# A change to a kernel

A Trainium2 kernel in raw Bass. Each change is traced through the code before it is run; then its result is given, and at the end why.

## The inputs

From the reference program:

~~~python
D_MODEL = 1024
BATCH = 1
SEQ = 512
DEPTH = 2
GRID_W = 64
CTX_LEN = 256
N_MIXERS = 2
N_GLA_LAYERS = (DEPTH + 1) // 2
N_MLA_LAYERS = DEPTH // 2
EPS = 1e-6
GLA_HEADS = 4
GLA_DK = D_MODEL // 2 // GLA_HEADS
GLA_DV = D_MODEL // GLA_HEADS
GLA_GATE_RANK = 16
GLA_GATE_NORMALIZER = 16.0
GLA_CHUNK = 64
GLA_IN = 2 * GLA_HEADS * GLA_DK + 2 * GLA_HEADS * GLA_DV
MLA_HEADS = 8
MLA_NOPE = 128
MLA_ROPE = 64
MLA_QK = MLA_NOPE + MLA_ROPE
MLA_V = 128
MLA_Q_RANK = 384
MLA_KV_RANK = 256
MLA_DOWN = MLA_Q_RANK + MLA_KV_RANK + MLA_ROPE
ROPE_THETA = 10000.0
ROPE_FREQS = MLA_ROPE // 4
Q_BLOCK = 128
D_FF = 2816
CONV_W = 3
CHUNK = 64
HEAD_DIM = 64
H_A = 8
LEFT_CHUNKS = 8
REL_MAX = 256
H_B = 4
H_C = 8
H_IDX = 4
D_IDX = 64
TOPK_MAX = 256
H_X = 4
MEM_LEN = 256
D_FF_2 = -(-8 * D_MODEL // (3 * 256)) * 256
QB = 128
W_A = H_A * HEAD_DIM
W_B = H_B * 2 * HEAD_DIM
W_C = H_C * HEAD_DIM
N_IN = 3 * W_A + 3 * W_B + 3 * W_C + H_IDX * D_IDX + D_IDX + H_IDX + 3 * D_MODEL
def setup_inputs(seed=0):
    out = dict(first_inputs(seed))
    for name, value in second_inputs(seed + 1).items():
        if name != "x":
            out[name + "_2"] = value
    return out
def setup_inputs(seed=0):
    import zlib
    import numpy as np
    out = dict(_drawn_inputs(seed))
    spreads = {}
    factors = {'gla_gate_b': 3.245,
     'gla_out_norm': 3.416,
     'mla_q_lora_norm': 8.0,
     'mla_kv_lora_norm': 3.79,
     'mla_q_norm': 8.0,
     'mla_k_norm': 8.0,
     'ffn_conv_b': 3.058,
     'norm_cross_2': 6.989,
     'mem_norm_2': 4.821}
    for name, (base, spread) in spreads.items():
        noise = np.random.default_rng([zlib.crc32(name.encode()), seed]).standard_normal(out[name].shape)
        drawn = base * np.exp(spread * noise) if base else spread * noise
        out[name] = __import__('jax').numpy.asarray(drawn.astype(out[name].dtype))
    for name, factor in factors.items():
        out[name] = (out[name] * factor).astype(out[name].dtype)
    return out
~~~

## The kernel

This version passes the check below. Parts that the changes do not touch are left out, as marked.

~~~python
import math
from contextlib import ExitStack
import numpy as np
import concourse.bass as bass
from concourse import mybir
F32 = mybir.dt.float32
F32R = mybir.dt.float32r
ALU = mybir.AluOpType
ACT = mybir.ActivationFunctionType
AXX = mybir.AxisListType.X
P = 128
D = 1024
DT = D // P
CTX, SEQ = 256, 512
# ... lines 15 to 23 left out
GLA_H, GLA_DK, GLA_DV, GLA_C = 4, 128, 256, 64
# ... lines 25 to 27 left out
HD = 64
# ... lines 29 to 32 left out
STAGE = 14756
# ... lines 34 to 47 left out
def shape_constants():
# ... lines 49 to 54 left out
    for name, half in (("perm_axial", 16), ("perm_half", 32)):
        first = (i // half) % 2 == 0
# ... lines 57 to 78 left out
        self.at = {}
        self.bank = {}
        self.chunk = {}
def build(nc, io, counts):
    known = counts.known
    ctx = ExitStack()
    with ctx:
# ... lines 86 to 96 left out
        eps = sb("eps", [P, 1])
# ... lines 98 to 103 left out
        HALF = DT * TOK
        WHOLE = 2 * HALF + STAGE
        shared = sb("shared", [P, WHOLE])
        base = nc.lookup_mloc(shared).addr
        def overlay(name, shape, dtype, at_word):
            return nc.alloc_sbuf_tensor_at(name, shape, dtype, offset=base + 4 * at_word)
# ... lines 110 to 126 left out
        def mat(name):
            return mats[:, MATS.index(name), :]
# ... lines 129 to 146 left out
        pe_done = ctx.enter_context(nc.semaphore("pe_done"))
        act_done = ctx.enter_context(nc.semaphore("act_done"))
        dve_done = ctx.enter_context(nc.semaphore("dve_done"))
# ... lines 150 to 158 left out
        def mark(e, *keys):
            counts.n[e] = counts.n.get(e, 0) + 1
            for k in keys:
                counts.at.setdefault(k, {})[e] = counts.n[e]
            return 1
        def at(key, e=None):
            if known is None:
                return 1
            if e is None:
                (n,) = known.at[key].values()
                return n
            return known.at[key].get(e, 0)
# ... lines 171 to 191 left out
        def piece(key, parts, split=False):
            plan.append((key, parts, split))
        def pieces(key, w, a, b, split=False, width=256):
            for i, c0 in enumerate(range(a, b, width)):
                piece((key, i), [(0, cols(w, c0, min(c0 + width, b)))], split)
        def weights_list():
# ... lines 198 to 214 left out
            def ffn(tag, up, down, extra):
# ... lines 216 to 220 left out
                def downs(g):
                    rows = down[128 * group(g)[0]:128 * (group(g)[-1] + 1), :]
# ... lines 223 to 272 left out
        for i, (key, parts, split) in enumerate(plan):
# ... lines 274 to 303 left out
        def slot_rest_dve(key):
            hi, lo = slot_parts(key)
# ... lines 306 to 331 left out
        def split_weights(key, half=None):
# ... lines 333 to 359 left out
        def take(key, bank=None):
            if bank is None:
                bank = turn[0] % 6
                turn[0] += 1
            counts.bank[key] = bank
            if bank_user[bank] is not None:
                if by_act := at(("free", bank_user[bank]), "act"):
                    nc.tensor.wait_ge(act_done, by_act)
                if by_dve := at(("free", bank_user[bank]), "dve"):
                    nc.tensor.wait_ge(dve_done, by_dve)
            bank_user[bank] = key
            return ps[:, bank, :]
        def bank_of(key):
            return ps[:, known.bank[key] if known else 0, :]
# ... lines 374 to 386 left out
        def norm_pe(items, bank=None):
            for key, src, sq, dst, mean, gains, shifts, r in items:
                n = src[0].shape[-1]
                k = src[0].shape[0]
                out = take(("ms", key), bank)[0:k, 0:n]
                for i in range(len(src)):
                    nc.tensor.wait_ge(act_done, at(("sq", key, i)))
                    m = nc.tensor.matmul(out, mean[0:k, 0:k], sq[i], start=(i == 0), stop=(i == len(src) - 1))
                m.then_inc(pe_done, mark("pe", ("ms", key)))
# ... lines 396 to 407 left out
        def squares_act(item):
            key, src, sq = item[0:3]
            for i in range(len(src)):
                nc.scalar.activation(sq[i], src[i], ACT.Square).then_inc(act_done, mark("act", ("sq", key, i)))
        def rstd_act(items, j, shift=True):
            key, src, sq, dst, mean, gains, shifts, r = items[j]
# ... lines 414 to 418 left out
            nc.scalar.wait_ge(pe_done, at(("ms", key)))
            nc.scalar.activation(r, bank_of(("ms", key))[0:k, 0:n], ACT.Ln, bias=eps[0:k, :]).then_inc(act_done, mark("act", ("ln", key), ("free", ("ms", key))))
            nc.scalar.wait_ge(act_done, at(("ln", key)))
            nc.scalar.activation(r, r, ACT.Exp, scale=-0.5).then_inc(act_done, mark("act", ("rstd", key)))
# ... lines 423 to 426 left out
        def shift_act(key, dst, shifts):
            if shifts is None:
                return
            for i in range(len(dst)):
                nc.scalar.wait_ge(dve_done, at(("scaled", key, i)))
                nc.scalar.activation(dst[i], dst[i], ACT.Identity, bias=shifts[i]).then_inc(act_done, mark("act", ("normed", key)))
        def norm_dve(items):
            for key, src, sq, dst, mean, gains, shifts, r in items:
                nc.vector.wait_ge(act_done, at(("rstd", key)))
                for i in range(len(src)):
                    m = nc.vector.scalar_tensor_tensor(dst[i], src[i], gains[i], r, ALU.mult, ALU.mult)
                    m.then_inc(dve_done, mark("dve", ("scaled", key, i), *([("normed", key)] if shifts is None else [])))
# ... lines 439 to 486 left out
        def square_act(spec, i):
            key, groups, gains, shifts = spec
# ... lines 489 to 498 left out
        def square_sum_dve(spec, i):
            if i < 0 or not summed_squares(spec)[i] or raw(spec):
                return
            key, groups, gains, shifts = spec
# ... lines 503 to 513 left out
        def raw_act(spec, n):
            key, groups, gains, shifts = spec
            nc.scalar.wait_ge(dve_done, at(("res", key, n, CTX)))
            nc.scalar.activation(MH[:, n, :], X[:, n, CTX:TOK], ACT.Identity, scale=gains(n, 0)).then_inc(
                act_done, mark("act", ("raw_high", key, n)))
        def raw_dve(spec, n):
            key, groups, gains, shifts = spec
            nc.vector.wait_ge(act_done, at(("raw_high", key, n)))
            nc.vector.scalar_tensor_tensor(ML[:, n, :], X[:, n, CTX:TOK], gains(n, 0), MH[:, n, :].bitcast(F32),
                                           ALU.mult, ALU.subtract).then_inc(dve_done, mark("dve", ("raw_low", key, n)))
# ... lines 524 to 537 left out
        def raw_scaled_dve(spec, dst, out, done):
            nc.vector.wait_ge(pe_done, at(out))
            nc.vector.tensor_tensor(dst, bank_of(out), norm_buffers(spec)[1][:, CTX:TOK], ALU.mult).then_inc(
                dve_done, mark("dve", ("free", out), done))
        def mean_pe(spec, i):
            key, groups, gains, shifts = spec
# ... lines 544 to 551 left out
            for t0, tn in token_parts(spec, u0, un):
                bank = 7 if t0 == groups[-1][0] else 6
                first = min(j for j in range(len(tiles)) if (t0, tn) in token_parts(spec, *tiles[j][1:]) and own_product(spec, j))
# ... lines 555 to 559 left out
        def hr_act(spec, t0, tn):
# ... lines 561 to 563 left out
            nc.scalar.activation(r, bank_of(("hms", key, t0))[:, 0:tn], ACT.Ln, bias=eps[:, :]).then_inc(
                act_done, mark("act", ("hln", key, t0), ("free", ("hms", key, t0))))
            nc.scalar.wait_ge(act_done, at(("hln", key, t0)))
            nc.scalar.activation(r, r, ACT.Exp, scale=-0.5).then_inc(act_done, mark("act", ("hr", key, t0)))
        def hnorm_act(spec, between=lambda i: None):
            key, groups, gains, shifts = spec
            if raw(spec):
                split_act(after(first_piece(spec)))
            for t0, tn in reversed(groups):
                hr_act(spec, t0, tn)
                for i, (k, u0, un) in enumerate(norm_tiles(groups)):
                    if u0 == t0:
# ... lines 576 to 578 left out
                        nc.scalar.activation(hs(k, t0, tn, groups is MAIN)[0], norm_buffers(spec)[0][:, i % 3, 0:tn], ACT.Identity,
                                             bias=shifts(k, 0 if t0 else 1) if shifts else 0.0).then_inc(
# ... lines 581 to 588 left out
        def hnorm_dve(spec, between=lambda i: None):
            key, groups, gains, shifts = spec
# ... lines 591 to 627 left out
        def first_mms3(spec, tiles):
            key, groups, gains, shifts = spec
# ... lines 630 to 656 left out
        def ada_pe(l, c, bank=None):
# ... lines 658 to 666 left out
        def ada_turn_pe(l, c, bank=None):
# ... lines 668 to 672 left out
        def ada_act(l, c):
# ... lines 674 to 677 left out
            nc.scalar.copy(ada_rows[:, c % 2, 0:P], bank_of(("ada", l, c))[:, 0:P]).then_inc(
# ... lines 679 to 694 left out
        def residual_pe(key, act_in, groups, spec, chunks=None, passes=None):
# ... lines 696 to 730 left out
        def residual_dve(key, groups, g, spec, early=()):
# ... lines 732 to 781 left out
        def stage_load(key, pairs):
            for dst, src in pairs:
                nc.gpsimd.dma_start(dst, src).then_inc(stage_loaded, 16)
# ... lines 785 to 789 left out
        def start_act():
# ... lines 791 to 796 left out
            for (key, src, sq, *_rest) in norms["n0"]:
                for k in range(DT):
                    nc.scalar.activation(sq[k], src[k], ACT.Square).then_inc(act_done, mark("act", ("sq", key, k)))
# ... lines 800 to 816 left out
        def input_round_act(part, ks):
            key, src, sq, dst, mean, gains, shifts, r = norms["n0"][part]
            for k in ks:
                nc.scalar.wait_ge(dve_done, at(("mod", 0, k // 4)))
                nc.scalar.wait_ge(dve_done, at(("scaled", key, k)))
                nc.scalar.activation(input_high(part, k), dst[k], ACT.Identity, bias=shifts[k]).then_inc(
                    act_done, mark("act", ("in_rounded", part, k)))
        def input_rest_dve(part, ks):
            key, src, sq, dst, mean, gains, shifts, r = norms["n0"][part]
            for k in ks:
                nc.vector.wait_ge(act_done, at(("in_rounded", part, k)))
                nc.vector.scalar_tensor_tensor(input_low(part, k), dst[k], shifts[k], input_high(part, k).bitcast(F32),
                                               ALU.add, ALU.subtract).then_inc(dve_done, mark("dve", ("in_split", part, k)))
# ... lines 830 to 833 left out
        def gate_w1_rest_dve():
            b = gla_buf()
            nc.vector.wait_ge(act_done, at(("w1_rounded",)))
            nc.vector.tensor_tensor(b["w1_lo"], b["w1"], b["w1_hi"].bitcast(F32), ALU.subtract).then_inc(
                dve_done, mark("dve", ("w1_split",)))
        def first_means_pe(part):
            key, src, sq, dst, mean, gains, shifts, r = part
            out = take(("ms", key))[:, 0:r.shape[1]]
            nc.tensor.wait_ge(dve_done, at(("sq_sum", key)))
            for k in (5, 6, 7):
                nc.tensor.wait_ge(act_done, at(("sq", key, k)))
                m = nc.tensor.matmul(out, mean, sq[k], start=(k == 5), stop=(k == 7))
            m.then_inc(pe_done, mark("pe", ("ms", key)))
# ... lines 847 to 856 left out
        def start_dve():
            nc.vector.memset(eps[:, :], EPS).then_inc(dve_done, mark("dve", ("eps",)))
# ... lines 859 to 862 left out
            for key, src, sq, *_rest in (ctx_part, main_part):
                for k in range(1, 6):
                    nc.vector.wait_ge(act_done, at(("sq", key, k)))
                    if k > 1:
                        nc.vector.wait_ge(dve_done, at(("sq_sum", key, k - 1)))
                    nc.vector.tensor_tensor(sq[k], sq[k], sq[k - 1], ALU.add).then_inc(
# ... lines 869 to 928 left out
        def gla_z_act():
            for t0, tn in reversed(ALL):
                nc.scalar.wait_ge(pe_done, at(("z", t0)))
                nc.scalar.copy(gb["z"][0:48, t0:t0 + tn], bank_of(("z", t0))[0:48, 0:tn]).then_inc(
# ... lines 933 to 997 left out
        def proj_act(h, what, i):
# ... lines 999 to 1002 left out
            elif what in ("q", "k"):
# ... lines 1004 to 1009 left out
                nc.scalar.activation(buf[:, t0:t0 + tn], bank_of((what, h, t0))[:, 0:tn], ACT.Identity,
                                     scale=GLA_DK ** -0.5 if what == "q" else 1.0).then_inc(
                                         act_done, mark("act", (what + "s", h), ("free", (what, h, t0))))
            elif what == "abs":
                t0, tn = ALL[i]
                for d in range(2):
# ... lines 1016 to 1018 left out
                    nc.scalar.activation(gb["E", d][:, t0:t0 + tn], bank_of(("g", h, d, t0))[:, 0:tn], ACT.Abs,
                                         bias=v("gate_b", 4 * d + h)).then_inc(
                                             act_done, mark("act", ("abs", h, d), ("abs_part", h, i), ("free", ("g", h, d, t0))))
            elif what == "soft":
                E = gb["E", i]
                nc.scalar.wait_ge(act_done, at(("abs", h, i)))
                nc.scalar.activation(E, E, ACT.Exp, scale=-1.0).then_inc(act_done, mark("act", ("eabs", h, i)))
                nc.scalar.wait_ge(act_done, at(("eabs", h, i)))
                nc.scalar.activation(E, E, ACT.Ln, bias=1.0).then_inc(act_done, mark("act", ("softplus", h, i)))
            elif what == "E1":
                nc.scalar.wait_ge(dve_done, at(("B", h, i)))
                nc.scalar.activation(gb["E", i], gb["B", i, p], ACT.Exp, scale=1.0 / GATE_NORM).then_inc(
                    act_done, mark("act", ("E1", h, i)))
            elif what == "E2":
                nc.scalar.wait_ge(dve_done, at(("QD", h, i)))
                nc.scalar.activation(gb["E", i], gb["B", i, p], ACT.Exp, scale=-1.0 / GATE_NORM).then_inc(
                    act_done, mark("act", ("E2", h, i)))
            elif what == "E3":
                nc.scalar.wait_ge(dve_done, at(("rest", h, i)))
                nc.scalar.activation(gb["E", i], gb["E", i], ACT.Exp, scale=1.0 / GATE_NORM).then_inc(
                    act_done, mark("act", ("E3", h, i)))
            elif what == "v":
# ... lines 1041 to 1043 left out
                nc.scalar.copy(gb["V", p][:, i, :], bank_of(("v", h, i))[:, 0:256]).then_inc(
# ... lines 1045 to 1047 left out
            else:
                for half in range(2):
                    nc.scalar.wait_ge(pe_done, at(("kt", h, i, half)))
                    nc.scalar.copy(gb["KT", i, p][:, 3 * half:3 * half + 3, :],
                                   bank_of(("kt", h, i, half))[:, 0:384].rearrange("p (t c) -> p t c", c=P)).then_inc(
# ... lines 1053 to 1056 left out
        def proj_dve(h, what, i):
# ... lines 1058 to 1071 left out
            elif what == "B":
# ... lines 1073 to 1075 left out
                nc.vector.tensor_tensor(G, G, E, ALU.subtract).then_inc(dve_done, mark("dve", ("G", h, i)))
# ... lines 1077 to 1084 left out
            elif what == "KI":
# ... lines 1086 to 1091 left out
                nc.vector.tensor_tensor(chunks(E), bl, chunks(B), ALU.subtract).then_inc(dve_done, mark("dve", ("rest", h, i)))
# ... lines 1093 to 1136 left out
        def mask_gla_dve(h, s):
            for d in range(2):
# ... lines 1139 to 1143 left out
                nc.vector.tensor_tensor(gb["A", d][:, s % 2, :], bank_of(("a", h, s))[:, 128 * d:128 * d + 128],
                                        mat(("mask_fwd", "mask_bwd")[d]), ALU.mult).then_inc(
                                            dve_done, mark("dve", ("A", h, s, d), ("free", ("a", h, s))))
        def state_gla_dve(h, s):
# ... lines 1148 to 1153 left out
            for i in range(2):
                for d in range(2):
# ... lines 1156 to 1158 left out
                    if n < 11:
# ... lines 1160 to 1165 left out
                        nc.vector.scalar_tensor_tensor(
                            gb["S", d][:, (n + 1) % 3, :], gb["S", d][:, n % 3, :], gb["EL", d, p][:, c:c + 1],
                            bank_of(("kv", h, s, c % 2))[:, 256 * d:256 * d + 256], ALU.mult, ALU.add).then_inc(
# ... lines 1169 to 1188 left out
                nc.scalar.activation(gb["SQ"][:, j % 2, :], head_tile(h, t), ACT.Square, scale=1.0 / 16.0,
                                     accum_out=gb["MS"][:, 0, h, t:t + 1]).then_inc(
                                         act_done, mark("act", ("hm", h), ("hsq_dump", h, j)))
        def head_rstd_act(h):
            r = gb["MS"][:, 1, h, 0:6]
            nc.scalar.wait_ge(act_done, at(("hm", h)))
            nc.scalar.activation(r, gb["MS"][:, 0, h, 0:6], ACT.Ln, bias=eps[:, :]).then_inc(act_done, mark("act", ("hln", h)))
            nc.scalar.wait_ge(act_done, at(("hln", h)))
            nc.scalar.activation(r, r, ACT.Exp, scale=-0.5).then_inc(act_done, mark("act", ("hr", h)))
# ... lines 1198 to 1227 left out
        def after_r(n):
# ... lines 1229 to 1237 left out
        def gla_y_rest_dve(h):
            for n in (2 * h, 2 * h + 1):
                nc.vector.wait_ge(act_done, at(("gy_rounded", n)))
                nc.vector.tensor_tensor(Y_LO[:, n, :], Y[:, n, CTX:TOK], Y_HI[:, n, :].bitcast(F32), ALU.subtract).then_inc(
                    dve_done, mark("dve", ("gy_split", n)))
        def gla_r_act(n, i):
# ... lines 1244 to 1248 left out
            nc.scalar.activation(Y[:, n, t0:t0 + tn], bank_of(("r", n, t0))[:, 0:tn], ACT.Silu).then_inc(
# ... lines 1250 to 1430 left out
        def rest_inter_dve(tag, j, t0):
            g, k = place(j)
            nc.vector.wait_ge(act_done, at(("inter_rounded", tag, j)))
            nc.vector.tensor_tensor(IL[:, g % 2, k, t0:TOK], conv[:, j % 2, 0, t0:TOK],
                                    IH[:, g % 2, k, t0:TOK].bitcast(F32), ALU.subtract).then_inc(
# ... lines 1436 to 1442 left out
        def conv_act(tag, l, groups, g, extra):
            for j in group(g):
# ... lines 1445 to 1448 left out
                for part in range(2):
                    t = 22 * part + j
                    for t0, tn in groups if j else reversed(groups):
                        key = ("up", tag, j, part, t0)
                        nc.scalar.wait_ge(pe_done, at(key))
                        nc.scalar.activation(
                            conv[:, j % 2, part, t0:t0 + tn], bank_of(key)[:, 0:tn], ACT.Identity,
                            scale=v("conv_w", 132 * l + 44 + t), bias=v("conv_b", 44 * l + t)).then_inc(
# ... lines 1457 to 1490 left out
        def swiglu_act(tag, g):
            for j in group(g):
# ... lines 1493 to 1498 left out
                else:
# ... lines 1500 to 1504 left out
                    nc.scalar.activation(gate, bank_of(key), ACT.Silu).then_inc(
# ... lines 1506 to 1508 left out
        def swiglu_dve(tag, g):
            for j in group(g):
# ... lines 1511 to 1520 left out
                else:
# ... lines 1522 to 1525 left out
                    nc.vector.tensor_tensor(value, bank_of(key), gate, ALU.mult).then_inc(
# ... lines 1527 to 1654 left out
        def attention(name, items, scale, P_, PT, small, combine=None, P1=None, banks=None):
# ... lines 1656 to 1711 left out
            def smax_dve(i):
                it = items[i]
                for c in range(len(it["prods"])):
# ... lines 1715 to 1719 left out
                    elif it["mask"] is not None:
                        if i >= 3:
                            nc.vector.wait_ge(pe_done, at((name, "t", i - 3, 0)))
                        bias, ready = it["mask"]
# ... lines 1724 to 1726 left out
                        nc.vector.tensor_tensor(S, s, bias, ALU.add).then_inc(dve_done, mark("dve", (name, "biased", i), *[("free", k) for k in skeys(i, c)], *([("bias_free", name[1], it["head"])] if name[2] == 0 else [])))
# ... lines 1728 to 1734 left out
                    nc.vector.tensor_scalar(sm(i, c, 1), sm(i, c, 0), -scale, None, ALU.mult).then_inc(dve_done, mark("dve", (name, "nmax", i, c)))
# ... lines 1736 to 1755 left out
            def exp_act(i):
# ... lines 1757 to 1764 left out
                for c in range(len(it["prods"])):
# ... lines 1766 to 1769 left out
                    nc.scalar.activation(p, s, ACT.Exp, scale=scale,
                                                     bias=sm(i, c, 1), accum_out=sm(i, c, 2)).then_inc(act_done, mark("act", (name, "e", i, c), (name, "e", i), *([] if biased else [("free", k) for k in skeys(i, c)])))
# ... lines 1772 to 1796 left out
        def pair_attention(name, items, P_, PT, small, s_banks, t_banks, o_banks, t_lag, pv_lag):
# ... lines 1798 to 1847 left out
            def smax_dve(i):
                it = items[i]
                nc.vector.wait_ge(pe_done, at((name, "scores", i)))
                src = scores_of(i)
                if name[2:] == (2,) and i == 0:
                    nc.vector.wait_ge(dve_done, at(("mask", name[1])))
                if it["bias"] is not None:
                    bias, ready = it["bias"]
# ... lines 1856 to 1859 left out
                    nc.vector.tensor_tensor(probs(i), src, bias, ALU.add).then_inc(
# ... lines 1861 to 1863 left out
                    src = probs(i)
                nc.vector.tensor_reduce(sm(i, 0), src, AXX, ALU.max, negate=True).then_inc(dve_done, mark("dve", (name, "nmax", i)))
# ... lines 1866 to 1873 left out
            def exp_act(i):
                biased = items[i]["bias"] is not None
# ... lines 1876 to 1878 left out
                src = probs(i) if biased else scores_of(i)
                for e in range(2):
                    nc.scalar.activation(probs(i)[:, e, :], src[:, e, :], ACT.Exp, bias=sm(i, 0)[:, e:e + 1],
# ... lines 1882 to 1901 left out
        def rope_pe(items, perm, banks=(None,)):
            for i, (key, a, k, ready) in enumerate(items):
# ... lines 1904 to 1908 left out
                mms(out, [(mat(perm)[0:k, 0:k], a)]).then_inc(pe_done, mark("pe", ("rot", key)))
        def rope_dve(items, tab, tmp):
            for i, (key, a, k, ready) in enumerate(items):
# ... lines 1912 to 1915 left out
                nc.vector.tensor_tensor(u, bank_of(("rot", key))[0:k, :], tab[0:k, 1, :], ALU.mult).then_inc(dve_done, mark("dve", ("ru", key), ("free", ("rot", key))))
# ... lines 1917 to 1919 left out
        def half_swap_pool(turn, rows, made, free=()):
# ... lines 1921 to 1925 left out
            k = rows.shape[1]
            for q in range(4):
                to, src = 32 * q, 32 * (q ^ 1)
                nc.gpsimd.dma_start(half_rows(turn)[to:to + 32, 0:k, :], rows[src:src + 32, :, :]).then_inc(half_moved[r], 16)
        def half_rope_dve(turn, items):
            r = turn % 2
            nc.vector.wait_ge(half_moved[r], 64 * (turn // 2 + 1))
            for i, (key, a) in enumerate(items):
                u = half_rows(turn)[:, i, :]
                nc.vector.tensor_tensor(u, u, btab[:, 1, :], ALU.mult).then_inc(dve_done, mark("dve", ("ru", key)))
                nc.vector.tensor_tensor(a, a, btab[:, 0, :], ALU.mult).then_inc(dve_done, mark("dve", ("rc", key)))
# ... lines 1937 to 1942 stand in the diff
        K4 = ma(4, TOK)
        V4 = ma(2, 6, 256)
        assert ma.at <= 2 * HALF
        ma = Carve(2 * HALF, arena_c)
        MP = ma(2, 2, TOK)
        QP = ma(2, SEQ)
        tabs = ma(2, SEQ)
        MR = ma(2, SEQ)
        MS = ma(32)
# ... lines 1952 to 1974 stand in the diff
            for t0, tn in ALL:
                add(("kpe", t0), [KPE[:, t0:t0 + tn]], "mean64", [v("k_norm_rope", 0)])
            for g in range(4):
                if g == 0:
                    add(("qp", g), [QP[:, g % 2, :]], "mean64", [v("q_norm_rope", 0)])
                for e in range(2):
                    add(("q", g, e), [Q4[:, 2 * (g % 2) + e, :]], "mean128", [v("q_norm_nope", 0)])
                if g:
                    add(("qp", g), [QP[:, g % 2, :]], "mean64", [v("q_norm_rope", 0)])
                for e in range(2):
                    for t0, tn in ALL:
                        add(("k", g, e, t0), [K4[:, 2 * (g % 2) + e, t0:t0 + tn]], "mean128", [v("k_norm_nope", 0)])
            return items
        LN = latent_norms()
        def lsq_act(key):
            (key, src, sq, dst, mean, gains, shifts, r), after_ms, after_r = LN[key]
            nc.scalar.wait_ge(act_done, at(("made", key)))
            for i in range(len(src)):
# ... lines 1993 to 2005 stand in the diff
            nc.scalar.wait_ge(act_done, at(("ln", key)))
            nc.scalar.activation(r, r, ACT.Exp, scale=-0.5).then_inc(act_done, mark("act", ("rstd", key)))
        def lmean_dve(key):
            norm_dve([LN[key][0]])
        down_tiles = ([(("dq", n), CQ[:, n, :], MAIN) for n in range(3)]
                      + [(("dkv", n), CKV[:, n, :], ALL) for n in range(2)] + [(("dkv", 2), KPE, ALL)])
        def down_first_pe():
            w0 = split_weights(("mla_down", 0))
            tiles = [(take((("dq", n), CTX)), lambda k, n=n: two(w0, k, 128 * n, 128 * n + 128), CTX, SEQ) for n in range(2)]
            first_mms3(hnorms["n1"], tiles).then_inc(pe_done, mark("pe", (("dq", 0), CTX), (("dq", 1), CTX),
                                                                   split_used(("mla_down", 0))))
        def down_tile_pe(n):
# ... lines 2018 to 2021 left out
            name, dst, groups = down_tiles[n]
# ... lines 2023 to 2030 left out
        def down_tile_act(n):
            name, dst, groups = down_tiles[n]
            if n % 2 == 0 and n:
                split_act(after(("mla_down", n // 2)))
            off = TOK - dst.shape[-1]
            for t0, tn in reversed(groups):
                nc.scalar.wait_ge(pe_done, at((name, t0)))
                nc.scalar.copy(dst[:, t0 - off:t0 - off + tn], bank_of((name, t0))[:, 0:tn]).then_inc(
# ... lines 2039 to 2046 left out
        def fill_bank(first):
            if first:
                return None
            fill_turn[0] += 1
            return 6 + fill_turn[0] % 2
        def unit_pe(g, unit, first=False):
# ... lines 2053 to 2057 left out
            elif what == "uq":
                nc.tensor.wait_ge(dve_done, at(("normed", ("cq",))))
                w = weights(wq).rearrange("p t (h c) -> p t h c", c=192)
                m = mms(take(("uq", g, a), fill_bank(first)), [(w[:, k, a, 0:128], CQ[:, k, :]) for k in range(3)])
                m.then_inc(pe_done, mark("pe", ("uq", g, a), used(wq)))
            elif what == "uqr":
                nc.tensor.wait_ge(dve_done, at(("normed", ("cq",))))
                w = weights(wq).rearrange("p t (h c) -> p t h c", c=192)
                out = take(("uqr", g), fill_bank(first))
# ... lines 2067 to 2070 left out
            elif what == "uk":
                e, i = a
                t0, tn = ALL[i]
                nc.tensor.wait_ge(dve_done, at(("normed", ("ckv", t0))))
                w = weights(wkv).rearrange("p t (h c) -> p t h c", c=256)
                m = mms(take(("uk", g, a), fill_bank(first))[:, 0:tn], [(w[:, k, e, 0:128], CKV[:, k, t0:t0 + tn]) for k in range(2)])
                m.then_inc(pe_done, mark("pe", ("uk", g, a), used(wkv)))
            elif what == "uv":
                nc.tensor.wait_ge(dve_done, at(("normed", ("ckv", ALL[a >= 2][0]))))
                w = weights(wkv).rearrange("p t (h c) -> p t h c", c=256)
                out = take(("uv", g, a), fill_bank(first))[:, 0:256].rearrange("p (h c) -> p h c", c=128)
# ... lines 2082 to 2088 stand in the diff
                w = weights(("mla_out", a // 2))
                if a == 0:
                    nc.tensor.wait_ge(act_done, at(("mO", 11)))
                m = mms(take(("mla_half", a), fill_bank(first)),
                        [(w[:, k, a % 2 * 128:a % 2 * 128 + 128], MO[:, k, :]) for k in range(6)])
                m.then_inc(pe_done, mark("pe", ("mla_half", a), used(("mla_out", a // 2))))
        def unit_act(g, unit):
            what, a = unit
            if what in ("uq", "uqr", "uk") and g >= 2:
                nc.scalar.wait_ge(pe_done, at(("mscores", 4 * g - 5)))
            if what == "down":
                down_tile_act(a)
            elif what == "uq":
                nc.scalar.wait_ge(pe_done, at(("uq", g, a)))
                nc.scalar.copy(Q4[:, 2 * (g % 2) + a, :], bank_of(("uq", g, a))).then_inc(
                    act_done, mark("act", ("free", ("uq", g, a)), ("made", ("q", g, a))))
            elif what == "uqr":
                nc.scalar.wait_ge(pe_done, at(("uqr", g)))
                nc.scalar.copy(QP[:, g % 2, :], bank_of(("uqr", g))).then_inc(
                    act_done, mark("act", ("free", ("uqr", g)), ("made", ("qp", g))))
            elif what == "uk":
# ... lines 2110 to 2112 left out
                nc.scalar.copy(K4[:, 2 * (g % 2) + e, t0:t0 + tn], bank_of(("uk", g, a))[:, 0:tn]).then_inc(
                    act_done, mark("act", ("free", ("uk", g, a)), ("made", ("k", g, e, t0))))
            elif what == "mean":
                lmean_ln_act(a)
        def unit_late_act(unit):
            what, a = unit
            if what == "sq":
                lsq_act(a)
            elif what == "mean":
                lmean_exp_act(a)
        def unit_dve(g, unit):
            what, a = unit
            if what == "down":
                down_tile_dve(a)
            elif what == "uv":
                if g >= 2:
                    nc.vector.wait_ge(pe_done, at(("mpv", 4 * g - 5)))
# ... lines 2130 to 2135 stand in the diff
                if a:
                    need_load(nc.vector, "axial")
                rope_dve(kpe_rope if a else q_rope(g), tabs, RT[:, a:a + 1, :])
            elif what == "out":
                nc.vector.wait_ge(pe_done, at(("mla_half", a)))
                x = X[:, a, CTX:TOK]
                nc.vector.scalar_tensor_tensor(x, bank_of(("mla_half", a)), mod_gate(1, 0)(a, 0), x, ALU.mult, ALU.add).then_inc(
                    dve_done, mark("dve", ("free", ("mla_half", a)), ("half_added",)))
        def latent_first_units():
            u = [("down", n) for n in range(3)] + [("sq", ("cq",)), ("down", 3), ("mean", ("cq",)), ("down", 4), ("down", 5)]
# ... lines 2146 to 2149 left out
            u += [("sq", key) for key in normed[:2]]
            for i, key in enumerate(normed):
                u += beside[i:i + 1]
                u += [("sq", later) for later in normed[i + 2:i + 3]]
                u.append(("mean", key))
                if key == ("qp", 0):
                    u.append(("rot", 1))
                if key == ("q", 0, 0):
                    u.append(("rot", 0))
            return u + [("uv", 3), ("uv", 4), ("uv", 5)]
        def latent_fill(g):
            q0, q1, qp = ("q", g, 0), ("q", g, 1), ("qp", g)
            k = [("k", g, e, t0) for e in range(2) for t0, tn in ALL]
            return [[("uq", 0), ("uq", 1)], [("uqr", 0), ("uk", (0, 0))], [("uk", (0, 1)), ("sq", q0), ("sq", q1)],
                    [("uk", (1, 0)), ("mean", q0)], [("uk", (1, 1)), ("mean", q1), ("sq", qp)], [("uv", 0), ("uv", 1), ("sq", k[0])],
                    [("uv", 2), ("mean", qp), ("sq", k[1])], [("uv", 3), ("mean", k[0]), ("sq", k[2])],
                    [("uv", 4), ("mean", k[1]), ("sq", k[3]), ("rot", 0)],
                    [("uv", 5), ("mean", k[2])], [("mean", k[3])], []]
# ... lines 2168 to 2182 left out
        def mscores_pe(i):
# ... lines 2184 to 2189 left out
            out = [[take(("mS", i, e, c), 2 * e + c)[:, 0:kn] for c, (k0, kn) in enumerate(KEYS)] for e in range(2)]
            for e in range(2):
                h = 2 * (g % 2) + e
                for c, (k0, kn) in enumerate(KEYS):
                    nc.tensor.matmul(out[e][c], Q4[:, h, qs], K4[:, h, k0:k0 + kn], start=True, stop=False)
            for c, (k0, kn) in enumerate(KEYS):
# ... lines 2196 to 2199 left out
        def mturn_pe(i, e):
            nc.tensor.wait_ge(dve_done, at(("mp", i)))
            for c in range(2):
                out = take(("mT", i, e, c), turn_bank(i, e, c))
                for k in range(3):
                    m = nc.tensor.transpose(out[:, 128 * k:128 * k + 128],
                                            MP[:, i % 2, e, 384 * c + 128 * k:384 * c + 128 * k + 128], mat("ident"))
# ... lines 2207 to 2228 left out
        def mexp_act(i):
# ... lines 2230 to 2232 left out
            for e in range(2):
                nc.scalar.activation(MP[:, i % 2, e, :], mscores_of()[:, e, :], ACT.Exp, scale=MLA_SCALE, bias=msm(i, 1)[:, e:e + 1],
# ... lines 2235 to 2249 left out
        def latent_pe():
            for unit in latent_first_units():
                unit_pe(0, unit, True)
            for s in range(MLA_N + 1):
                g, slots = latent_slots(s)
                if s < MLA_N:
                    mscores_pe(s)
                for unit in slots[0]:
# ... lines 2258 to 2260 left out
                for unit in slots[1]:
# ... lines 2262 to 2264 left out
                for unit in slots[2]:
# ... lines 2266 to 2269 left out
        def latent_act():
# ... lines 2271 to 2273 left out
            for s in range(MLA_N + 1):
                g, slots = latent_slots(s)
                for e in range(2):
                    for unit in slots[e]:
                        unit_act(g, unit)
                    if s:
                        mpt_act(s - 1, e)
                    for unit in slots[e]:
                        unit_late_act(unit)
                if s < MLA_N:
                    mexp_act(s)
                for unit in slots[2]:
                    unit_act(g, unit)
                    unit_late_act(unit)
# ... lines 2288 to 2293 stand in the diff
                g, slots = latent_slots(s)
                for unit in slots[0]:
                    if unit[0] == "uv":
                        unit_dve(g, unit)
                if s < MLA_N:
                    mmax_dve(s)
                for unit in slots[1]:
                    if unit[0] == "uv":
                        unit_dve(g, unit)
                for unit in slots[0] + slots[1]:
                    if unit[0] != "uv":
                        unit_dve(g, unit)
                for unit in slots[2]:
# ... lines 2307 to 2310 left out
                for unit in slots[2]:
# ... lines 2312 to 2314 left out
        def m_at(at, *shape):
            return Carve(at, arena_m)(*shape)
        OO = {0: m_at(0, 4, SEQ), 2: m_at(2048, 4, SEQ), 1: m_at(15680, 4, SEQ)}
        KB = {0: m_at(4096, 4, SEQ), 2: m_at(8192, 4, SEQ), 1: m_at(4096, 4, SEQ)}
# ... lines 2319 to 2339 left out
        YTB = m_at(14400, 2, SEQ)
# ... lines 2341 to 2361 left out
        def half_move(l, h):
            turn = len(HALVES) * l + h
            what, a = HALVES[h]
            if what == "idx":
                rows = m_at(15680 + 512 * a[0], len(a), SEQ)
                made = [("dve" if n < 2 else "act", ("ips", l, n)) for n in a]
            else:
                n, j = a
                rows = (OO, KB)[n][what][:, j:j + 2, :]
                made = [("act", ("qks", l, what, n, j + 1))]
                if (what, a) == (2, (0, 0)):
                    made.append(("pe", ("lg", l, 3, 3)))
# ... lines 2374 to 2395 left out
        def idx_act(l):
            nc.scalar.wait_ge(pe_done, at(("ip", l, 2)))
            for e in range(2):
                nc.scalar.copy(KIX[64 * e:64 * e + 64, :], bank_of(("ip", l, 2))[0:64, :]).then_inc(
                    act_done, mark("act", ("ips", l, 2)))
            nc.scalar.copy(WIT[64:68, :], bank_of(("ip", l, 2))[64:68, :]).then_inc(
# ... lines 2402 to 2481 left out
        def qk_copy_act(part):
            _, l, b, n, t, c = part
            key = part[:5]
            if c == 3:
# ... lines 2486 to 2488 left out
                nc.scalar.activation((OO, KB)[n][b][:, t, :], ps[:, FILL[t % 2], :], ACT.Identity,
                                     scale=1.0 if n else HD ** -0.5).then_inc(
# ... lines 2491 to 2591 left out
        def pair_steps_dve(l, b, nxt, rounds):
# ... lines 2593 to 2604 left out
            first = 2 if nxt == 2 else 6
# ... lines 2606 to 2633 left out
        def bias_ready(l, h):
            def ready(eng):
                eng.wait_ge(bias_loaded[(8 * l + h) % 3], 16 * ((8 * l + h) // 3 + 1))
                eng.memset(TT[0:64, (8 * l + h) % 3, 448:512], NEG).then_inc(dve_done, mark("dve", ("bias", l, h)))
                eng.wait_ge(dve_done, at(("bias", l, h)))
# ... lines 2639 to 2651 left out
        def mix_attention(l, b):
# ... lines 2653 to 2665 left out
            for hp in range(4):
                for qt in range(4):
                    n = 128 * qt + 128
                    qs = slice(128 * qt, 128 * qt + 128)
                    if b == 0:
                        bias = (bias_pair(l, hp, qt), pair_bias_ready(l, hp) if qt == 0 else None)
                    else:
                        m = MQ[qt]
                        bias = (m.rearrange("p (o n) -> p o n", o=1).broadcast_to([P, 2, n]), None)
# ... lines 2675 to 2688 left out
        def lambda_rest_dve(l):
            nc.vector.wait_ge(act_done, at(("le", l)))
            nc.vector.tensor_tensor(LAM[:, 5:6], LAM[:, 3:4], LAM[:, 2:3], ALU.subtract).then_inc(dve_done, mark("dve", ("ld", l)))
# ... lines 2692 to 2735 left out
        def sigmoid_act(l, b, c, j):
# ... lines 2737 to 2742 left out
            nc.scalar.activation(g, ps[:, gate_bank(b, c, j), :], ACT.Exp, scale=-1.0).then_inc(
                act_done, mark("act", ("free", key), ("gexp", l, i)))
            nc.scalar.wait_ge(act_done, at(("gexp", l, i)))
            nc.scalar.activation(g, g, ACT.Ln, bias=1.0).then_inc(act_done, mark("act", ("gln", l, i)))
            nc.scalar.wait_ge(act_done, at(("gln", l, i)))
            nc.scalar.activation(g, g, ACT.Exp, scale=-1.0).then_inc(act_done, mark("act", ("sig", l, i)))
# ... lines 2749 to 2754 left out
        def gated_dve(l, b, c, j):
# ... lines 2756 to 2759 left out
            dst = y if b == 0 else YTB[:, i % 2, :]
# ... lines 2761 to 2766 left out
            nc.vector.tensor_tensor(dst, bank_of(("mu", l, b, c, j)), GSB[:, i % 2, :], ALU.mult).then_inc(
                dve_done, mark("dve", ("free", ("mu", l, b, c, j)), ("gated", l, i)))
            if b:
                nc.vector.wait_ge(dve_done, at(("gated", l, i)))
                nc.vector.tensor_tensor(y, y, dst, ALU.add).then_inc(dve_done, mark("dve", ("summed", l, i)))
# ... lines 2772 to 2808 left out
        def o_rest_dve(l, b):
            for k in range(4):
# ... lines 2811 to 2813 left out
                nc.vector.tensor_tensor(o_low(b, k), OO[b][:, k, :], OH[b][k].bitcast(F32), ALU.subtract).then_inc(
# ... lines 2815 to 2853 left out
        def y_rest_dve(l, ks):
            for k in ks:
                nc.vector.wait_ge(act_done, at(("y_rounded", l, k)))
                nc.vector.tensor_tensor(ML[:, k, :], Y2[k], MH[:, k, :].bitcast(F32), ALU.subtract).then_inc(
# ... lines 2858 to 2914 left out
        def cross_act(l):
            for n, dst, w in (("xk", XK, CTX), ("xq", XQ, SEQ)):
                if n == "xq":
                    split_act(after(("xq", l)))
                for j in range(2):
                    nc.scalar.wait_ge(pe_done, at((n, l, j)))
                    nc.scalar.activation(dst[:, j, :], bank_of((n, l, j))[:, 0:w], ACT.Identity,
                                         scale=HD ** -0.5 if n == "xq" else 1.0).then_inc(
# ... lines 2923 to 2937 left out
        def xv_act(l, t):
            nc.scalar.wait_ge(pe_done, at(("xv", l, t)))
            nc.scalar.copy(XV[:, t, :], bank_of(("xv", l, t))[:, 0:CTX]).then_inc(
# ... lines 2941 to 2972 left out
        def memory_norm():
            a = Carve(3 * SEQ + TOK)
            x = [X[:, k, 0:CTX] for k in range(DT)]
            sq = a(DT, CTX)
# ... lines 2977 to 3021 left out
        def _(sp):
            sp.dma_start(X[:, :, :], io["xT"]).then_inc(x_loaded, 16)
            for i, (key, parts, split) in enumerate(plan):
# ... lines 3025 to 3031 left out
                for c0, src in parts:
                    sp.dma_start(slot[:, :, c0:c0 + src.shape[2]], src).then_inc(slot_loaded[i % SLOTS], 16)
# ... lines 3034 to 3142 left out
def kernel(**inputs):
# ... lines 3144 to 3165 left out
    at = np.clip(384 + np.arange(P)[:, None] - np.arange(SEQ)[None], -63, 256) + 63
# ... lines 3167 to 3173 left out
    first = Counts()
# ... lines 3175 to 3179 left out
~~~

## The check

Each version is built for the chip and then run in the instruction-level simulator with its race detector on. The run must end, and the outputs must be finite and agree with the reference within bounds. A version can fail by a data race, a semaphore race, a deadlock, NaN or inf, wrong values, a read of memory that it has not written, or a refusal by the build. The simulator fills memory that was never written with NaN and refuses most reads of bytes that still belong to an earlier tile.

## Change 1, to the kernel above

~~~diff
--- before.py
+++ after.py
@@ -1937,6 +1937,7 @@
                 nc.vector.wait_ge(dve_done, at(("rc", key)))
                 nc.vector.tensor_tensor(a, a, u, ALU.add).then_inc(dve_done, mark("dve", ("roped", key)))
         arena_c = overlay("arena_c", [P, WHOLE], F32, 0)
+        arena_cr = overlay("arena_cr", [P, WHOLE], F32R, 0)
         ma = Carve(0, arena_c)
         MO = ma(8, SEQ)
         Q4 = ma(4, SEQ)
@@ -1952,23 +1953,32 @@
         CQ = ma(3, SEQ)
         CKV = ma(2, TOK)
         KPE = ma(TOK)
+        sq_at = ma.at
         SQ = ma(3, SEQ)
         MPT = ma(2, TOK)
+        sq_hi_at, mean_r_at = ma.at, ma.at + 2 * SEQ
+        ma(2 * SEQ + 2 * P)
         RT = spare
+        MEAN_R = {"mean128": arena_cr[:, mean_r_at:mean_r_at + P], "mean64": arena_cr[:, mean_r_at + P:mean_r_at + 2 * P]}
+        MEAN_OF = {"mean384": ("mean128", 1.0 / 3.0), "mean256": ("mean128", 0.5), "mean128": ("mean128", 1.0), "mean64": ("mean64", 1.0)}
         MLA_SCALE = 192 ** -0.5
+        sq_parts = {}
         def latent_norms():
             items, slots, rows = {}, [], []
+            sq_parts.clear()
             def add(key, tiles, mean, gains):
                 sq, after_ms = [], []
-                for t in tiles:
-                    n = len(slots)
+                for i, t in enumerate(tiles):
+                    n, w = len(slots), t.shape[-1]
                     after_ms.append(slots[n - 3] if n >= 3 else None)
-                    sq.append(SQ[:, n % 3, 0:t.shape[-1]])
+                    sq.append(SQ[:, n % 3, 0:w])
+                    hi, lo = sq_hi_at + SEQ * (n % 2), sq_at + SEQ * (n % 3)
+                    sq_parts[key, i] = (arena_cr[:, hi:hi + w], arena_cr[:, lo:lo + w], slots[n - 2] if n >= 2 else None)
                     slots.append(key)
                 after_r = rows[-2] if len(rows) >= 2 else None
                 r = MR[:, len(rows) % 2, 0:tiles[0].shape[-1]]
                 rows.append(key)
-                items[key] = ((key, tiles, sq, tiles, mat(mean), gains, None, r), after_ms, after_r)
+                items[key] = ((key, tiles, sq, tiles, MEAN_OF[mean], gains, None, r), after_ms, after_r)
             add(("cq",), [CQ[:, k, :] for k in range(3)], "mean384", [v("q_lora_norm", k) for k in range(3)])
             for t0, tn in ALL:
                 add(("ckv", t0), [CKV[:, k, t0:t0 + tn] for k in range(2)], "mean256", [v("kv_lora_norm", k) for k in range(2)])
@@ -1993,13 +2003,37 @@
                 if after_ms[i]:
                     nc.scalar.wait_ge(pe_done, at(("ms", after_ms[i])))
                 nc.scalar.activation(sq[i], src[i], ACT.Square).then_inc(act_done, mark("act", ("sq", key, i)))
+        def lsq_dve(key):
+            (key, src, sq, dst, mean, gains, shifts, r), after_ms, after_r = LN[key]
+            for i in range(len(src)):
+                hi, lo, hi_after = sq_parts[key, i]
+                if hi_after:
+                    nc.vector.wait_ge(pe_done, at(("ms_tile", hi_after)))
+                nc.vector.wait_ge(act_done, at(("sq", key, i)))
+                nc.vector.tensor_copy(hi, sq[i]).then_inc(dve_done, mark("dve", ("sq_hi", key, i)))
+                nc.vector.wait_ge(dve_done, at(("sq_hi", key, i)))
+                nc.vector.tensor_tensor(lo, sq[i], hi.bitcast(F32), ALU.subtract).then_inc(dve_done, mark("dve", ("sq_lo", key, i)))
+        def mean_matrices_dve():
+            for name, m in MEAN_R.items():
+                nc.vector.tensor_copy(m, mat(name)).then_inc(dve_done, mark("dve", ("mean_r",)))
+        def lmean_pe(key, bank):
+            (key, src, sq, dst, (mean, scale), gains, shifts, r), after_ms, after_r = LN[key]
+            k, n = src[0].shape
+            out = take(("ms", key), bank)[0:k, 0:n]
+            nc.tensor.wait_ge(dve_done, at(("mean_r",)))
+            for i in range(len(src)):
+                hi, lo, hi_after = sq_parts[key, i]
+                nc.tensor.wait_ge(dve_done, at(("sq_lo", key, i)))
+                nc.tensor.matmul(out, MEAN_R[mean][0:k, 0:k], hi[0:k, :], start=(i == 0), stop=False)
+                m = nc.tensor.matmul(out, MEAN_R[mean][0:k, 0:k], lo[0:k, :], start=False, stop=(i == len(src) - 1))
+                m.then_inc(pe_done, mark("pe", ("ms_tile", key), *([("ms", key)] if i == len(src) - 1 else [])))
         def lmean_ln_act(key):
             (key, src, sq, dst, mean, gains, shifts, r), after_ms, after_r = LN[key]
             k, n = r.shape
             if after_r:
                 nc.scalar.wait_ge(dve_done, at(("scaled", after_r, len(LN[after_r][0][1]) - 1)))
             nc.scalar.wait_ge(pe_done, at(("ms", key)))
-            nc.scalar.activation(r, bank_of(("ms", key))[0:k, 0:n], ACT.Ln, bias=eps[0:k, :]).then_inc(
+            nc.scalar.activation(r, bank_of(("ms", key))[0:k, 0:n], ACT.Ln, scale=mean[1], bias=eps[0:k, :]).then_inc(
                 act_done, mark("act", ("ln", key), ("free", ("ms", key))))
         def lmean_exp_act(key):
             r = LN[key][0][7]
@@ -2082,7 +2116,7 @@
                 m = mms(out, [(CKV[:, k, 128 * a:128 * a + 128], w[:, k, :, 128:256]) for k in range(2)])
                 m.then_inc(pe_done, mark("pe", ("uv", g, a), used(wkv)))
             elif what == "mean":
-                norm_pe([LN[a][0]], fill_bank(first))
+                lmean_pe(a, fill_bank(first))
             elif what == "rot":
                 rope_pe(kpe_rope if a else q_rope(g), "perm_axial", (fill_bank(first),))
             elif what == "out":
@@ -2130,6 +2164,8 @@
                 nc.vector.wait_ge(pe_done, at(("uv", g, a)))
                 nc.vector.tensor_copy(V4[:, g % 2, a, :], bank_of(("uv", g, a))[:, 0:256]).then_inc(
                     dve_done, mark("dve", ("free", ("uv", g, a)), ("vmade", g)))
+            elif what == "sq":
+                lsq_dve(a)
             elif what == "mean":
                 lmean_dve(a)
             elif what == "rot":
@@ -2288,6 +2324,7 @@
                 if s:
                     mo_act(s - 1)
         def latent_dve():
+            mean_matrices_dve()
             for unit in latent_first_units():
                 unit_dve(0, unit)
             for s in range(MLA_N + 1):
~~~

### Trace

1. The diff, in order.
 - Hunk 1 adds `arena_cr`, an F32R view of the whole shared buffer at word 0, alongside `arena_c`.
 - Hunk 2 records `sq_at`, reserves `2 * SEQ + 2 * P` words after `MPT` for a two-slot hi ring and two F32R mean matrices, defines `MEAN_R`, `MEAN_OF` and `sq_parts`, and replaces the matrix in each norm item by a (name, scale) pair.
 - Hunk 3 adds `lsq_dve`, `mean_matrices_dve` and `lmean_pe`, with new keys `sq_hi`, `sq_lo`, `mean_r`, `ms_tile`, and puts `scale=mean[1]` into the Ln.
 - Hunk 4 moves unit "mean" on PE from `norm_pe` to `lmean_pe`.
 - Hunk 5 gives DVE a "sq" unit.
 - Hunk 6 calls `mean_matrices_dve()` first in `latent_dve`.

2. Space in the second carve. `TOK` is 768 and `HALF` is 8 * 768 = 6144 words, so the carve starts at word 12288. The pieces are `MP` 3072, `QP` 1024, `tabs` 1024, `MR` 1024, `MS` 32, `CQ` 1536, `CKV` 1536, `KPE` 768, `SQ` 1536, `MPT` 1536, and the new 1280. The sum is 14368 words, or 57472 bytes. `STAGE` is 14756 words, or 59024 bytes, so 1552 bytes remain and the carve fits.

3. Do the views match the carved places? `sq_at` is taken just before `SQ = ma(3, SEQ)`, so `lo = sq_at + SEQ * (n % 3)` is exactly the slot of `SQ[:, n % 3, 0:w]`. The hi slots take words 13088 to 14111 of the stage, then mean128 at 14112 and mean64 at 14240, ending at 14368. They do not overlap each other or `MPT`.

4. Operands. `tensor_copy(hi, sq[i])` is an SBUF copy on VectorE with a cast to F32R. `tensor_tensor(lo, sq[i], hi.bitcast(F32), ALU.subtract)` writes the same words that it reads at the same index. The Trainium skill's VectorE page limits the two-port modes, where an overlapping copy goes wrong, to single-source instructions, and the two inputs both start at partition 0. PE then reads F32R on both sides. Nothing is illegal here.

5. Scale. `mean384` becomes mean128 with 1/3, that is 1/384, and `mean256` becomes mean128 with 0.5, that is 1/256. Ln computes func(scale * in + bias), so eps is added after the scaling, as it should be. In each group `start` is true for the first hi product only, and `stop` for the last lo product.

6. Is `SQ` reuse still ordered now that DVE writes lo there? ACT rewrites slot n only after `wait_ge(pe_done, at(("ms", after_ms[i])))` for the owner of slot n-3. That PE count follows the last lo product of the key, and PE waited on `sq_lo` for it. Hence both the DVE accesses and the PE reads of the old slot are over.

7. How does a key with several tiles resolve? `mark` runs `counts.at.setdefault(k, {})[e] = counts.n[e]`, so a key marked more than once on one engine keeps its last count. `at(key)` then returns that single number from the finished first pass. `sq_hi` and `sq_lo` carry i and are distinct. `ms_tile` is marked as `("ms_tile", key)` without i, once per tile.

8. The hi ring for `("cq",)`, the first `add`, with three tiles:
 - i=0: n=0, hi slot 0, `hi_after` None. `slots` becomes [cq].
 - i=1: n=1, hi slot 1, `hi_after` None. `slots` becomes [cq, cq].
 - i=2: n=2, hi slot 0, `slots[n - 2]` is slots[0], which is cq itself.

 So tile 2 of cq waits on `("ms_tile", ("cq",))`, the key it belongs to.

9. What value is that? In `lmean_pe` cq marks `ms_tile` three times in a row. Let PE's count be N before the unit; tile 0 gives N+1, tile 1 gives N+2, tile 2 gives N+3. The stored value is N+3. The release really needed for hi slot 0 is N+1.

10. Running both engines:
 - DVE in `lsq_dve(("cq",))`, i=0 and 1: copies hi, subtracts lo, increments `sq_lo` for 0 and 1.
 - DVE, i=2: `nc.vector.wait_ge(pe_done, at(("ms_tile", hi_after)))` waits for pe_done >= N+3, before the copy and the subtract of tile 2.
 - PE in `lmean_pe`: tile 0 passes and pe_done reaches N+1; tile 1 passes and it reaches N+2.
 - PE, i=2: `nc.tensor.wait_ge(dve_done, at(("sq_lo", key, 2)))` waits for the subtract that DVE has not issued.

 PE's third product needs DVE's subtract, and DVE's subtract needs PE's third product. Each engine runs its stream in program order, so neither passes.

11. Could another PE increment lift pe_done to N+3? PE stands inside the loop at tile 2, and every `pe_done` mark is on PE's own stream; the counts are cumulative, so N+3 is that blocked instruction. Could the unit order avoid it? In `latent_first_units`, `("sq", ("cq",))` comes before `("mean", ("cq",))` in one list used by both engines, and it is reached on every run.

12. Do other keys also wait on themselves? The first ckv norm has n=3 and 4, with slots[1] and slots[2], both cq. The second has n=5 and 6, with slots[3] and slots[4], both the earlier ckv. Later keys have one tile each, so n-2 is always an earlier key. Only cq has three tiles over a ring of two.

13. `mean_matrices_dve` writes words 14112 to 14367 of the stage at the beginning of `latent_dve`. Which earlier buffers use those words, and what orders their readers, is in lines left out. It marks ("mean_r",) twice on DVE and PE waits for the later count, so the read of the matrices itself is ordered.

14. Weighing. The space, the dtypes, the scaling and the reuse of `SQ` hold. The hi-ring wait for tile 2 of cq is circular on every schedule, in the first norm of the latent phase, and stops the run before any of its results can be compared. A race on the newly claimed words is only possible and rests on unseen lines. The forecast is a deadlock between VectorE and TensorE.

Verdict before the run: it deadlocks (chance of passing: 3 in 100).

### Result

The version deadlocked.

~~~text
DeadlockException: Deadlock detected!
simulate(): machine quiescent with 20 timeline(s) still parked — deadlock:
  core 0 I-23331: parked on SemWait { wait: SyncWait { sync_type: semaphore, id: 100, ant_name: Some("pe_done"), wait_mode: sem_ge_imm, wait_value: Some(618), wait_reg: None }, receive_overhead_ns: 8 }
  core 0 I-29376: parked on SemWait { wait: SyncWait { sync_type: semaphore, id: 100, ant_name: Some("pe_done"), wait_mode: sem_ge_imm, wait_value: Some(618), wait_reg: None }, receive_overhead_ns: 11 }
  core 0 I-34242: parked on SemWait { wait: SyncWait { sync_type: semaphore, id: 101, ant_name: Some("act_done"), wait_mode: sem_ge_imm, wait_value: Some(917), wait_reg: None }, receive_overhead_ns: 35 }
[cut]
~~~

## Trying a fix

Steps 7 to 10 found it. The two `pe_done` waits for 618 fit that N+3, which `("ms", ("cq",))` shares, so N is 615 and tile 2 needs only 616. The repair must give `ms_tile` its tile index, both at the mark and in `hi_after`.

~~~diff
--- before.py
+++ after.py
@@ -1974,5 +1974,5 @@
                     sq.append(SQ[:, n % 3, 0:w])
                     hi, lo = sq_hi_at + SEQ * (n % 2), sq_at + SEQ * (n % 3)
-                    sq_parts[key, i] = (arena_cr[:, hi:hi + w], arena_cr[:, lo:lo + w], slots[n - 2] if n >= 2 else None)
+                    sq_parts[key, i] = (arena_cr[:, hi:hi + w], arena_cr[:, lo:lo + w], list(sq_parts)[n - 2] if n >= 2 else None)
                     slots.append(key)
                 after_r = rows[-2] if len(rows) >= 2 else None
@@ -2009,5 +2009,5 @@
                 hi, lo, hi_after = sq_parts[key, i]
                 if hi_after:
-                    nc.vector.wait_ge(pe_done, at(("ms_tile", hi_after)))
+                    nc.vector.wait_ge(pe_done, at(("ms_tile", *hi_after)))
                 nc.vector.wait_ge(act_done, at(("sq", key, i)))
                 nc.vector.tensor_copy(hi, sq[i]).then_inc(dve_done, mark("dve", ("sq_hi", key, i)))
@@ -2027,5 +2027,5 @@
                 nc.tensor.matmul(out, MEAN_R[mean][0:k, 0:k], hi[0:k, :], start=(i == 0), stop=False)
                 m = nc.tensor.matmul(out, MEAN_R[mean][0:k, 0:k], lo[0:k, :], start=False, stop=(i == len(src) - 1))
-                m.then_inc(pe_done, mark("pe", ("ms_tile", key), *([("ms", key)] if i == len(src) - 1 else [])))
+                m.then_inc(pe_done, mark("pe", ("ms_tile", key, i), *([("ms", key)] if i == len(src) - 1 else [])))
         def lmean_ln_act(key):
             (key, src, sq, dst, mean, gains, shifts, r), after_ms, after_r = LN[key]
~~~

`sq_parts` holds one entry per tile in slot order, so entry n-2 names the hi slot's last user. Tile 2 of cq then waits for tile 0 only, which PE can finish. Counts and space stay unchanged. Two risks remain: in left-out lines, a unit on PE may need a norm that DVE has queued behind a later square, and the new words may race with earlier or later users. A pass is somewhat more likely than not. Chance of passing: 62 in 100.

The patched version passed the check.

The pass confirms that the run now ends, with values within bounds and no race reported; the patched version was not run on a chip. It cures the fault: tile 2 of `("cq",)` waits for tile 0 of that key, and no overlap or part of the change is given up. No other printed place needs mending. The forecast's two risks were guesses at left-out lines, and neither appeared in the simulator.

## Why change 1 failed

The deciding rule, that a wait must not need work queued behind it on its own engine, comes from the code. Before the change, the `SQ` ring had three slots for the three tiles of `("cq",)`, so `slots[n - 3]` never named the key being squared, and, past the bank's release in `take`, PE's products waited only on ScalarE's squares. The Trainium skill's page on debugging hangs lists unsatisfiable semaphore waits as a cause, so a chip would hang too (not run).

The trace in hindsight. The forecast of a deadlock was right, and steps 8 to 10 decided it. The "third product" of step 10 means the third tile's pair of products, since each tile has a hi and a lo product. Step 13 left open the earlier users of words 14112 to 14367; the patched version keeps those words and no race was reported, which settles the simulator only. Step 10 places PE at tile 2 of the mean unit; the message does not show which instruction PE was parked on, and left-out lines of `("down", 3)` come before it.

To carry over. When a buffer ring with fewer slots than one key has tiles gets a release semaphore, check that the release is recorded per tile; a key marked several times under one name yields its last count, and the tile can wait on itself.
